# A change to a kernel

A Trainium2 kernel in raw Bass. Each change is traced through the code before it is run; then its result is given, and at the end why.

## The inputs

From the reference program:

~~~python
D_MODEL = 1024
BATCH = 1
SEQ = 512
DEPTH = 2
CHUNK = 64
Q_BLOCK = 128
N_MIXERS = 4
HEAD_DIM = 64
GW = D_MODEL // N_MIXERS
HG = GW // HEAD_DIM
CG = GW // HG
DQ = HEAD_DIM // 2
RW_DECAY_RANK = 32
RW_A_RANK = 32
RW_GATE_RANK = 64
RW_GN_EPS = 64e-5
SG_CHUNK = 128
D_FF = 2816
FFN_CONV = 3
ROPE_THETA = 10000.0
EPS = 1e-6
NEG_INF = -1e30
A_SIZES = [GW, GW, GW, RW_DECAY_RANK, RW_A_RANK, RW_GATE_RANK]
B_SIZES = [GW, GW, GW]
C_SIZES = [GW, GW]
D_SIZES = [GW, GW, GW, HG]
GROUP_COLS = [sum(A_SIZES), sum(B_SIZES), sum(C_SIZES), sum(D_SIZES)]
N_IN = sum(GROUP_COLS)
DEPTH_2 = 1
GRID_W = 64
CTX_LEN = 256
N_MIXERS_2 = 2
GLA_HEADS = 4
GLA_KDIM = D_MODEL // 2
GLA_VDIM = D_MODEL
GLA_KHEAD = GLA_KDIM // GLA_HEADS
GLA_VHEAD = GLA_VDIM // GLA_HEADS
GLA_GATE_RANK = 16
GLA_GATE_NORM = 16.0
GLA_CHUNK = 64
POOL_WINDOWS = (2, 4, 8, 16)
POOL_GROUP = D_MODEL // len(POOL_WINDOWS)
N_EXPERTS = 16
N_EXPERT_GROUPS = 4
TOP_K = 2
D_EXPERT = D_MODEL // 2
def setup_inputs(seed=0):
    out = dict(first_inputs(seed))
    for name, value in second_inputs(seed + 1).items():
        if name != "x":
            out[name + "_2"] = value
    return out
def setup_inputs(seed=0):
    import zlib
    import numpy as np
    out = dict(_drawn_inputs(seed))
    spreads = {}
    factors = {'rw_a0': 4.173,
     'rw_k_k': 22.183,
     'rw_k_a': 3.582,
     'rw_ln_g': 4.36,
     'rw_ln_b': 8.0,
     'df_lam_q1': 8.0,
     'df_lam_k1': 7.702,
     'df_lam_q2': 3.647,
     'df_lam_k2': 2.998,
     'df_q_g': 8.0,
     'df_k_g': 5.031,
     'df_sub_g': 2.764,
     'sg_b': 3.221,
     'sg_ln_g': 4.397,
     'sg_ln_b': 7.712,
     'fx_q_g': 5.176,
     'fx_k_g': 8.0,
     'ffn_conv_b': 3.388,
     'c_ctx_2': 3.059,
     'norm1_g_2': 3.927,
     'gla_b_gate_2': 2.702,
     'gla_norm_g_2': 16.006,
     'final_g_2': 8.61,
     'norm2_g_2': 8.0,
     'b_router_2': 6.357}
    for name, (base, spread) in spreads.items():
        noise = np.random.default_rng([zlib.crc32(name.encode()), seed]).standard_normal(out[name].shape)
        drawn = base * np.exp(spread * noise) if base else spread * noise
        out[name] = jnp.asarray(drawn.astype(out[name].dtype))
    for name, factor in factors.items():
        out[name] = (out[name] * factor).astype(out[name].dtype)
    return out
~~~

## The kernel

This version passes the check below. Parts that the changes do not touch are left out, as marked.

~~~python
import math
from contextlib import ExitStack, contextmanager
import numpy as np
# ... lines 4 to 9 stand in the diff
P = 128
D = 1024
KT = D // P
S = 512
# ... lines 14 to 18 left out
RING = 4
CH = 64
NCH = S // CH
E_N = 16
DE = 512
ET = DE // P
# ... lines 25 to 32 left out
        ("lam_vec", 128), ("ffn_tap", 176), ("ffn_bias", 44)]
COLS2 = [("norm1_g", 8), ("norm2_g", 8), ("final_g", 8), ("b_gate", 8), ("gla_norm_g", 2), ("b_router", 16)]
# ... lines 35 to 41 stand in the diff
    for name, width in table:
        at[name] = n
        n += width
    return at, n
C_AT, C_N = offsets(COLS)
C2_AT, C2_N = offsets(COLS2)
K_AT, K_N = offsets(CONST)
class Core:
# ... lines 50 to 57 stand in the diff
        self.y = sb("y", KT, S)
        self.ring = sb("ring", 4 * FT * P)
        self.vt = sb("vt", 4, 1024)
        self.k = sb("k", K_N)
        self.cols = sb("cols", C_N)
# ... lines 63 to 68 stand in the diff
        self.small2 = sb("small2", 256)
        self.acc = [self.y[:, 2 * i:2 * i + 2, :].rearrange("p a n -> p (a n)") for i in range(4)]
        self.acc += [self.vt[:, i, :] for i in range(2)]
        self.piece = [self.vt[:, 2 + i, :] for i in range(2)]
        self.ps = ctx.enter_context(nc.psum_tensor("ps", [P, 8, 512], F32))
    def sem(self, name):
        stack, sems = self.groups[-1]
# ... lines 76 to 81 stand in the diff
            self.groups.append((stack, []))
# ... lines 83 to 85 left out
    def const(self, name, width=None):
        at = K_AT[name]
        return self.k[:, at:at + (width or dict(CONST)[name])]
    def col(self, name, i=0, n=1):
        at = C_AT[name] + i
        return self.cols[:, at:at + n]
    def slot(self, s, size=D):
# ... lines 93 to 100 left out
class Chain:
    def __init__(self, eng, sem):
        self.eng, self.sem, self.n = eng, sem, 0
    def __call__(self, ins):
        self.n += 1
        ins.then_inc(self.sem, 1)
        self.eng.wait_ge(self.sem, self.n)
def load_constants(c):
    nc, dram = c.nc, c.dram
    loaded = c.sem("const_loaded")
    with nc.Block() as block:
        @block.sync
        def _(sp):
            sp.dma_start(c.k[:, :], dram["const"]).then_inc(loaded, 16)
            for t in range(KT):
                sp.dma_start(c.x[:, t, :], dram["xT"][t, :, :]).then_inc(loaded, 16)
            sp.wait_ge(loaded, 16 * (KT + 1))
class AdaLN:
    def __init__(self, c, name, which, width=6 * D):
        self.c, self.which, self.per_row = c, which, width // D
        self.pieces = KT * self.per_row
        self.loaded = [c.sem(f"{name}_piece_loaded{i}") for i in range(2)]
        self.used = c.sem(f"{name}_piece_used")
    def load(self, queue):
        for n in range(self.pieces):
            kt, j = divmod(n, self.per_row)
            if n >= 2:
                queue.wait_ge(self.used, n - 1)
            src = self.c.dram["ada"][bass.ds(self.which, 1), :, kt, j * D:(j + 1) * D]
            queue.dma_start(self.c.piece[n % 2], src.rearrange("a p n -> p (a n)")).then_inc(self.loaded[n % 2], 16)
    def add(self, dve, first, last):
        c, nc = self.c, self.c.nc
        for n in range(first, last):
            kt, j = divmod(n, self.per_row)
            dve.wait_ge(self.loaded[n % 2], 16 * (n // 2 + 1))
            out, cond = c.acc[j], c.cond[:, kt:kt + 1]
            if kt == 0:
                ins = nc.vector.tensor_scalar(out, c.piece[n % 2], cond, None, ALU.mult)
            else:
                dve.wait_ge(self.used, n - self.per_row + 1)
                ins = nc.vector.scalar_tensor_tensor(out, c.piece[n % 2], cond, out, ALU.mult, ALU.add)
            ins.then_inc(self.used, 1)
def load_cond(c, name, which):
    nc, dram = c.nc, c.dram
    loaded, ready = c.sem(f"{name}_cond_loaded"), c.sem(f"{name}_cond_ready")
    def scalar(act):
# ... lines 147 to 149 left out
        nc.scalar.activation(c.cond[:, :], c.small[:, 0:KT], ACT.Silu).then_inc(ready, 1)
    return scalar, ready
def adaln_finish(c, name, which, dst, width=6 * D):
    nc, dram = c.nc, c.dram
    summed, biased, loaded = c.sem(f"{name}_summed"), c.sem(f"{name}_biased"), c.sem(f"{name}_bias_loaded")
# ... lines 155 to 163 left out
                last = nc.tensor.matmul(c.ps[:, 0, t:t + 1], c.acc[t // KT][:, t % KT * P:(t % KT + 1) * P], c.const("ones", 1),
                                        start=True, stop=True)
# ... lines 166 to 172 left out
def norm_modulate(c, name, x, h, gain, scale, shift, n_tok=S, extra_act=None, extra_sp=None, tmp=None):
# ... lines 174 to 178 left out
    with nc.Block() as block:
# ... lines 180 to 187 left out
                last = nc.tensor.matmul(c.ps[:, 0, 0:n_tok], c.const("ones"), h[:, t, :], start=(t == 0),
                                        stop=(t == KT - 1))
            last.then_inc(summed, 1)
        @block.scalar
        def _(act):
# ... lines 193 to 198 left out
            nc.scalar.activation(rs, rs, ACT.Exp, scale=-0.5).then_inc(rs_ready, 1)
# ... lines 200 to 219 left out
    def __init__(self, c, name, n_tiles, weights, k_tiles=KT, size=D):
        self.c, self.n, self.weights, self.kt, self.size = c, n_tiles, weights, k_tiles, size
        assert n_tiles % RING == 0
        self.loaded = [c.sem(f"{name}_w_loaded{s}") for s in range(RING)]
        self.multiplied = c.sem(f"{name}_multiplied")
        self.emptied = c.sem(f"{name}_bank_emptied")
# ... lines 226 to 228 left out
    def load(self, sp):
        with sp.Fori(1, self.n // RING) as g:
            for s in range(RING):
                sp.wait_ge(self.multiplied, (g - 1) * RING + s + 1)
                sp.dma_start(self.c.slot(s, self.size), self.weights(g * RING + s)).then_inc(self.loaded[s], 16)
    def multiply(self, pe, rhs):
        nc, c = self.c.nc, self.c
        def tile(s, g):
            pe.wait_ge(self.loaded[s], 16 * (g + 1))
            w = c.slot(s, self.size)
            for kt in range(self.kt):
                last = nc.tensor.matmul(c.ps[:, s, :], w[:, kt * P:(kt + 1) * P], rhs(kt), start=(kt == 0),
                                        stop=(kt == self.kt - 1))
            last.then_inc(self.multiplied, 1)
# ... lines 243 to 255 left out
def residual_tiles(c, lin, dve, gate, first=0, last=KT):
# ... lines 257 to 267 left out
    at = RING * D + i * S
# ... lines 269 to 271 left out
    blocks, blocks_out = c.sem(f"{name}_v_transposed"), c.sem(f"{name}_v_copied")
# ... lines 273 to 358 left out
            nc.vector.tensor_tensor_scan(f_abs, c.const("ones", 1)[0:4, :].to_broadcast([4, S]), f_gate, 0.0, ALU.mult,
                                         ALU.add).then_inc(f_dve, 1)
# ... lines 361 to 382 left out
    turned, copied, summed = c.sem(f"{name}_turned"), c.sem(f"{name}_copied"), c.sem(f"{name}_summed")
# ... lines 384 to 480 left out
    turned, copied, summed = c.sem(f"{name}_turned"), c.sem(f"{name}_copied"), c.sem(f"{name}_summed")
# ... lines 482 to 616 left out
    gelu, loaded, mean_of, centred = (c.sem(f"{name}_{n}") for n in ("gelu", "w_loaded", "mean", "centred"))
    squared, var, rs_ready, normed = (c.sem(f"{name}_{n}") for n in ("squared", "var", "rs_ready", "normed"))
    turned, copied, mixed, out = (c.sem(f"{name}_{n}") for n in ("turned", "copied", "mixed", "out"))
# ... lines 620 to 643 left out
                last = nc.tensor.matmul(c.ps[:, 0, :], c.const("ones"), v[t], start=(t == 0), stop=(t == 1))
# ... lines 645 to 647 left out
                last = nc.tensor.matmul(c.ps[:, 1, :], c.const("ones"), sq[t], start=(t == 0), stop=(t == 1))
# ... lines 649 to 703 left out
    def __init__(self, c):
        self.c, self.used = c, 0
        self.keep = [dict(ax=self.tiles(2), xT=self.tiles(2), kaT=self.tiles(2), rT=self.tiles(2), b_tok=self.tiles(2),
                          k_tok=self.tiles(2), v_tok=self.tiles(1), r=self.tiles(1), gate=self.tiles(1),
                          bonus=self.tiles(1)) for _ in range(2)]
        self.bx, self.kx = self.tiles(2), self.tiles(2)
        at = self.used
        self.temp = [self.tiles(1) for _ in range(9)]
        self.used = at
        self.group = [[self.tiles(1) for _ in range(5)] for _ in range(2)]
        self.lora = self.c.y[:, 0, :]
        self.pt = [self.c.y[:, 1, :], self.c.p[:, IN_T - 1, :]]
        self.last_decay = c.small[:, 96:112]
    def tiles(self, n):
        c, i = self.c, self.used
        if n == 2 and i % 2:
            i += 1
        self.used = i + n
        if i < 8:
            return c.h[:, i:i + n, :].rearrange("p a n -> p (a n)")
        if i < 24:
            return c.p[:, T_B + i - 8:T_B + i - 8 + n, :].rearrange("p a n -> p (a n)")
        if i < 38:
            return scratch(c, i - 24, n)
        flat = c.vt[:, :, :].rearrange("p b n -> p (b n)")
        assert i + n <= 46
        return flat[:, (i - 38) * S:(i - 38 + n) * S]
# ... lines 731 to 763 left out
    loaded, zeroed = c.sem(f"{name}_lora_loaded"), c.sem(f"{name}_zeroed")
    lora, sig, dec, exps = (c.sem(f"{name}_{n}") for n in ("lora", "sig", "decay", "exps"))
    kk_raw, kk_sq, kk_ss, kk_cl, kk_rs = (c.sem(f"{name}_{n}") for n in ("kk_raw", "kk_sq", "kk_ss", "kk_cl", "kk_rs"))
    vx_s, v_turn, v_tok, bon_in, bon = (c.sem(f"{name}_{n}") for n in ("vx", "v_turn", "v_tok", "bon_in", "bon"))
    gate_s, chain_s, act_chain = c.sem(f"{name}_gate"), c.sem(f"{name}_dve"), c.sem(f"{name}_act")
# ... lines 769 to 876 left out
        A, B, LO, C2, E2 = w.group[g]
# ... lines 878 to 919 left out
                            last = nc.tensor.transpose(unit(bank[0], n), unit(PT, n), c.const("ident"))
# ... lines 921 to 935 left out
                    nc.tensor.transpose(unit(c.ps[:, 4 * g, :], n), w.bx[:, u * P:(u + 1) * P], c.const("ident"))
# ... lines 937 to 996 left out
    mean, cent, sq, var, rs_s, chain_s = (c.sem(f"{name}_{n}") for n in ("mean", "cent", "sq", "var", "rs", "chain"))
# ... lines 998 to 1104 left out
                chain(nc.vector.tensor_tensor(c.y[:, Y_A + q, :], y[q], w.keep[q]["gate"], ALU.mult))
# ... lines 1106 to 1108 left out
    hidden = c.sem(f"{name}_hidden")
    work = [c.y[:, s, :] for s in range(RING)]
    rounds = up.n // RING
    GATES = (1, 3)
    def tap(i, t):
        at = C_AT["ffn_tap"]
# ... lines 1115 to 1125 left out
            def tile(s, g):
                act.wait_ge(up.multiplied, g * RING + s + 1)
                nc.scalar.activation(work[s], c.ps[:, s, :], ACT.Identity, bias=tap(3, g * RING + s),
                                     scale=tap(2, g * RING + s)).then_inc(tapped, 1)
# ... lines 1130 to 1163 left out
    def __init__(self, nc):
        self.nc = nc
# ... lines 1166 to 1170 left out
    engine, body = out
# ... lines 1172 to 1191 left out
    nc, dram = c.nc, c.dram
# ... lines 1193 to 1200 left out
    mod = lambda i: c.mod[:, i * KT:(i + 1) * KT]
# ... lines 1202 to 1260 left out
        flat = lambda t: t.rearrange("p a n -> p (a n)")
        h, y, vt = flat(c.h[:, :, :]), flat(c.y[:, :, :]), flat(c.vt[:, :, :])
# ... lines 1263 to 1265 left out
        self.low = vt[:, 12 * CTX:15 * CTX]
# ... lines 1267 to 1274 left out
        self.tot, self.half, self.em, self.step = (c.small[:, 24 * i:24 * i + 24] for i in range(4))
# ... lines 1276 to 1278 left out
    of = lambda first: lambda t: c.dram["gla_in"][bass.ds(first + t, 1), :, :].rearrange("a p n -> p (a n)")
# ... lines 1280 to 1316 left out
            def tile(s, g):
                pe.wait_ge(kv.loaded[s], 16 * (g + 1))
                wt = c.slot(s)
                for x, bank, n in ((c.h, s, S), (w.ctx_h, RING + s, CTX)):
                    for kt in range(KT):
                        last = nc.tensor.matmul(c.ps[:, bank, 0:n], wt[:, kt * P:(kt + 1) * P], x[:, kt, :],
                                                start=(kt == 0), stop=(kt == KT - 1))
                last.then_inc(kv.multiplied, 1)
# ... lines 1325 to 1347 left out
    z, z_in, ln_in, soft, gate, scanned = (c.sem(f"{name}_{n}") for n in ("z", "z_in", "ln_in", "soft", "gate", "scan"))
    exps, q_done, k_done, chain_s = (c.sem(f"{name}_{n}") for n in ("exps", "q", "k", "chain"))
# ... lines 1350 to 1441 left out
def gla_scan(c, name, w, head):
    nc = c.nc
    scored, masked, update, added, state, summed = (c.sem(f"{name}_{n}") for n in
                                                    ("scored", "masked", "update", "added", "state", "summed"))
    squared, ms, rs_s, silu, chain_s = (c.sem(f"{name}_{n}") for n in ("squared", "ms", "rs", "silu", "chain"))
# ... lines 1447 to 1458 left out
    t1 = [w.cum[:, 0:S], w.cum[:, S:2 * S]]
    with nc.Block() as block:
        @block.tensor
        def _(pe):
# ... lines 1463 to 1468 left out
            def update_of(z, s):
# ... lines 1470 to 1472 left out
                if s >= 2:
                    pe.wait_ge(added, 2 * (s - 2) + z + 1)
# ... lines 1475 to 1502 left out
                last = nc.tensor.matmul(c.ps[:, 1, :], c.const("ones"), sq[j], start=(j == 0), stop=(j == 1))
            last.then_inc(ms, 1)
        @block.scalar
        def _(act):
            for j in range(2):
                r = c.p[:, w.r + 2 * head + j, :]
                nc.scalar.activation(r, r, ACT.Silu).then_inc(silu, 1)
# ... lines 1510 to 1513 left out
            nc.scalar.activation(rs, c.ps[:, 1, :], ACT.Ln, bias=c.const("eps"), scale=1.0 / (2 * P)).then_inc(rs_s, 1)
            act.wait_ge(rs_s, 1)
            nc.scalar.activation(rs, rs, ACT.Exp, scale=-0.5).then_inc(rs_s, 1)
        @block.vector
        def _(dve):
# ... lines 1519 to 1525 left out
            for s in range(STEPS - 1):
                for z in range(2):
# ... lines 1528 to 1533 left out
                    at = step_col(z, s)
                    decay = w.step[:, at:at + 1]
                    if s == 0:
                        nc.vector.tensor_copy(new, u).then_inc(added, 1)
                    else:
                        dve.wait_ge(state, n - 1)
                        nc.vector.tensor_tensor(new, u, old, ALU.add).then_inc(added, 1)
                    dve.wait_ge(added, n + 1)
# ... lines 1542 to 1544 left out
            dve.wait_ge(silu, 2)
            for j in range(2):
# ... lines 1547 to 1569 stand in the diff
            for b in range(B):
                for kt in range(KT):
# ... lines 1572 to 1591 stand in the diff
                chain(nc.vector.tensor_tensor(sel[:, b * E_N:(b + 1) * E_N], score[:, b * E_N:(b + 1) * E_N], bias,
# ... lines 1593 to 1611 left out
            for i in range(4):
                for j in range(i + 1, 4):
                    chain(nc.vector.tensor_tensor(ge, groups[:, :, i], groups[:, :, j], ALU.is_ge))
                    chain(nc.vector.tensor_tensor(wins[:, :, i], wins[:, :, i], ge, ALU.add))
                    chain(nc.vector.tensor_tensor(wins[:, :, j], wins[:, :, j], ge, ALU.subtract))
                    chain(nc.vector.tensor_scalar(wins[:, :, j], wins[:, :, j], 1.0, None, ALU.add))
# ... lines 1618 to 1746 stand in the diff
    col = lambda n, k=8: c.cols2[:, C2_AT[n]:C2_AT[n] + k]
    tmp = c.ring[:, RING * D:]
    w = Gla(c)
    with c.stages():
        ctx_loaded = c.sem("ctx_loaded")
        with nc.Block() as block:
            @block.sync
            def _(sp):
                sp.dma_start(c.cols2[:, :], dram["cols2"]).then_inc(ctx_loaded, 16)
                for t in range(KT):
                    sp.dma_start(w.ctx_x[:, t, :], dram["ctxT"][t, :, :]).then_inc(ctx_loaded, 16)
# ... lines 1758 to 1764 left out
    for head in range(4):
        with c.stages():
            gla_prepare(c, f"gla_prep{head}", w, head)
# ... lines 1768 to 1773 stand in the diff
            @block.sync
            def _(sp):
                gla_out.prefetch(sp)
# ... lines 1777 to 1787 stand in the diff
        norm_modulate(c, "final", c.x, c.h, col("final_g"), None, None, tmp=tmp)
        stored = c.sem("out_stored")
        with nc.Block() as block:
            @block.sync
            def _(sp):
                for t in range(KT):
                    sp.dma_start(dram["out"][t, :, :], c.h[:, t, :]).then_inc(stored, 16)
                sp.wait_ge(stored, 16 * KT)
def first_adaln(c, name, which, cond, dst, width):
    nc = c.nc
    cond_load, ready = load_cond(c, name, cond)
    sums = AdaLN(c, name, which, width)
# ... lines 1800 to 1809 left out
def build(nc, dram):
    with ExitStack() as ctx:
        c = Core(nc, ctx, dram)
        with c.stages():
            load_constants(c)
            first_adaln(c, "ctx_mod", 2, 3, c.ctxmod[:, :], 2 * D)
        with c.stages():
            first_adaln(c, "mod0", 0, 0, c.mod[:, :], 6 * D)
        with nc.Fori(0, L) as layer:
            with c.stages():
                block_one_layer(c, layer)
        block_two(c)
def kernel(**inputs):
    import concourse.bacc as bacc
    from concourse.bass_utils import run_bass_kernel_spmd
# ... lines 1825 to 1831 stand in the diff
    return np.ascontiguousarray(r.results[0]["out"].reshape(D, S).T).reshape(1, S, D)
def host_layout(i):
    f = np.float32
    A = {k: np.asarray(v) for k, v in i.items()}
    def tiles(w, k_tiles=None):
        K, N = w.shape
        return np.ascontiguousarray(w.reshape(K // P, P, N // P, P).transpose(2, 1, 0, 3).reshape(N // P, P, K))
    def cols(v):
        return v.reshape(-1, P).T
# ... lines 1841 to 1853 left out
    for l in range(L):
# ... lines 1855 to 1859 left out
        part = {
# ... lines 1861 to 1866 left out
            "sg_ln_b": cols(A["sg_ln_b"][l]), "fx_q_g": np.tile(A["fx_q_g"][l], 2)[:, None],
# ... lines 1868 to 1871 left out
        packed.append(np.concatenate([part[n].astype(f, copy=False) for n, _ in COLS], axis=1))
# ... lines 1873 to 1884 left out
    low = np.zeros((D, 64), f)
# ... lines 1886 to 1892 left out
    part = {"norm1_g": cols(A["norm1_g_2"][0]), "norm2_g": cols(A["norm2_g_2"][0]), "final_g": cols(A["final_g_2"]),
            "b_gate": cols(A["gla_b_gate_2"][0].reshape(-1)), "gla_norm_g": cols(A["gla_norm_g_2"][0]),
            "b_router": np.tile(A["b_router_2"][None, :], (P, 1))}
# ... lines 1896 to 1902 stand in the diff
    f = np.float32
# ... lines 1904 to 1927 left out
    k["gla_f"] = np.tile((t[None, :] >= t[:, None]).astype(f), (2, 4))
# ... lines 1929 to 1932 stand in the diff
~~~

## The check

Each version is built for the chip and then run in the instruction-level simulator with its race detector on. The run must end, and the outputs must be finite and agree with the reference within bounds. A version can fail by a data race, a semaphore race, a deadlock, NaN or inf, wrong values, a read of memory that it has not written, or a refusal by the build. The simulator fills memory that was never written with NaN and refuses most reads of bytes that still belong to an earlier tile.

## Change 1, to the kernel above

~~~diff
--- before.py
+++ after.py
@@ -4,6 +4,8 @@
 import concourse.bass as bass
 from concourse import mybir
 F32 = mybir.dt.float32
+F32R = mybir.dt.float32r
+I32 = mybir.dt.int32
 ACT = mybir.ActivationFunctionType
 ALU = mybir.AluOpType
 AXX = mybir.AxisListType.X
@@ -35,7 +37,7 @@
 CONST = [("ident", 128), ("ones", 128), ("bo64", 128), ("bo32", 128), ("perm", 128), ("cos", 512), ("sin", 512),
          ("mask_causal", 128), ("mask_chunk", 128), ("scan", 512), ("m_ld", 512), ("m_ldT", 512), ("m_loT", 512),
          ("m_kaT", 512), ("m_r", 512), ("ident4", 512), ("gla_f", 256), ("gla_b", 256), ("eps", 1), ("gn_eps", 1),
-         ("kk_shift", 1)]
+         ("kk_shift", 1), ("before", 128), ("iota", 128)]
 KK_SCALE = 2.0 ** 40
 def offsets(table):
     at, n = {}, 0
@@ -50,8 +52,11 @@
     def __init__(self, nc, ctx, dram):
         self.nc, self.ctx, self.dram = nc, ctx, dram
         self.groups = []
+        self.address = {}
         def sb(name, *shape):
-            return ctx.enter_context(nc.sbuf_tensor(name, [P, *shape], F32))
+            t = ctx.enter_context(nc.sbuf_tensor(name, [P, *shape], F32))
+            self.address[name] = nc.sbuf_base - 4 * math.prod(shape)
+            return t
         self.x = sb("x", KT, S)
         self.h = sb("h", KT, S)
         self.p = sb("p", IN_T, S)
@@ -63,6 +68,8 @@
         self.mod = sb("mod", NMOD)
         self.w2b = sb("w2b", 4, 1024)
         self.cols2 = sb("cols2", C2_N)
+        self.o_lo = ctx.enter_context(nc.sbuf_tensor("o_lo", [P, D], F32R))
+        self.numbers = ctx.enter_context(nc.sbuf_tensor("numbers", [P, 32], I32))
         self.cond = sb("cond", KT)
         self.ctxmod = sb("ctxmod", 2 * KT)
         self.small = sb("small", 128)
@@ -76,6 +83,8 @@
         s = stack.enter_context(self.nc.semaphore(name))
         sems.append(s)
         return s
+    def alias(self, name, of, at, shape, dtype):
+        return self.nc.alloc_sbuf_tensor_at(name, [P, *shape], dtype, offset=self.address[of] + 4 * at)
     @contextmanager
     def stages(self):
         with ExitStack() as stack:
@@ -1547,23 +1556,21 @@
                 gain = c.cols2[:, C2_AT["gla_norm_g"] + j:C2_AT["gla_norm_g"] + j + 1]
                 chain(nc.vector.scalar_tensor_tensor(t1[j], c.ps[:, 2 + j, :], gain, rs, ALU.mult, ALU.mult))
                 chain(nc.vector.tensor_tensor(c.y[:, 2 * head + j, :], t1[j], c.p[:, w.r + 2 * head + j, :], ALU.mult))
-def route(c, name):
+def route(c, name, m):
     nc = c.nc
-    B = S // P
-    loaded, logits, sig, gates, turned, turned_out, stored, chain_s = (
-        c.sem(f"{name}_{n}") for n in ("loaded", "logits", "sig", "gates", "turned", "turned_out", "stored", "chain"))
+    B = m.B
+    names = ("loaded", "logits", "sig", "chosen", "placed", "chain", "turned", "high", "low")
+    loaded, logits, sig, chosen_s, placed, chain_s, turned, high, low = (c.sem(f"{name}_{n}") for n in names)
     router_w = c.p[:, 0, 0:KT * E_N]
-    cell = [c.p[:, 1 + i, 0:B * E_N] for i in range(9)]
-    score, sel, rank, best_in, top, t0, t1, gs, chosen = cell
+    cell = [c.p[:, 1 + i, :] for i in range(13)]
+    score, sel, rank, best_in, top, t0, t1, gs, chosen, slot, cnt, big, num = (x[:, 0:B * E_N] for x in cell)
+    wide = c.p[:, 14, :]
     four = lambda t: t.rearrange("p (g e) -> p g e", e=4)
-    gT = c.p[0:E_N, 12, :]
     with nc.Block() as block:
         @block.sync
         def _(sp):
             sp.dma_start(router_w, c.dram["router"]).then_inc(loaded, 16)
-            sp.wait_ge(turned_out, 1)
-            sp.dma_start(c.dram["gates"], gT).then_inc(stored, 16)
-            sp.wait_ge(stored, 16)
+            sp.wait_ge(loaded, 16)
         @block.tensor
         def _(pe):
             pe.wait_ge(loaded, 16)
@@ -1572,20 +1579,42 @@
                     last = nc.tensor.matmul(c.ps[:, 0, b * E_N:(b + 1) * E_N], c.h[:, kt, b * P:(b + 1) * P],
                                             router_w[:, kt * E_N:(kt + 1) * E_N], start=(kt == 0), stop=(kt == KT - 1))
             last.then_inc(logits, 1)
-            pe.wait_ge(gates, 1)
+            for n in range(2 * B):
+                b, half = divmod(n, 2)
+                if n >= 6:
+                    pe.wait_ge(low, n - 5)
+                for i in range(4):
+                    last = nc.tensor.transpose(c.ps[:, 2 + n % 6, i * P:(i + 1) * P],
+                                               c.h[:, 4 * half + i, b * P:(b + 1) * P], c.const("ident"))
+                last.then_inc(turned, 1)
+            pe.wait_ge(chosen_s, 1)
             for b in range(B):
-                last = nc.tensor.transpose(c.ps[0:E_N, 1, b * P:(b + 1) * P], chosen[:, b * E_N:(b + 1) * E_N],
-                                           c.const("ident"))
-            last.then_inc(turned, 1)
+                at = c.ps[:, 1, b * E_N:(b + 1) * E_N]
+                for b2 in range(b + 1):
+                    lhsT = c.const("before") if b2 == b else c.const("ones")
+                    nc.tensor.matmul(at, lhsT, top[:, b2 * E_N:(b2 + 1) * E_N], start=(b2 == 0), stop=(b2 == b))
+            for b in range(B):
+                last = nc.tensor.matmul(c.ps[:, 1, B * E_N:(B + 1) * E_N], c.const("ones"),
+                                        top[:, b * E_N:(b + 1) * E_N], start=(b == 0), stop=(b == B - 1))
+            last.then_inc(placed, 1)
         @block.scalar
         def _(act):
             act.wait_ge(logits, 1)
             nc.scalar.activation(score, c.ps[:, 0, 0:B * E_N], ACT.Sigmoid).then_inc(sig, 1)
-            act.wait_ge(turned, 1)
-            nc.scalar.activation(gT, c.ps[0:E_N, 1, :], ACT.Copy).then_inc(turned_out, 1)
+            for n in range(2 * B):
+                b, half = divmod(n, 2)
+                act.wait_ge(turned, n + 1)
+                nc.scalar.activation(m.h_hi[:, b, half * S:(half + 1) * S], c.ps[:, 2 + n % 6, :], ACT.Copy
+                                     ).then_inc(high, 1)
         @block.vector
         def _(dve):
             chain = Chain(dve, chain_s)
+            for n in range(2 * B):
+                b, half = divmod(n, 2)
+                dve.wait_ge(high, n + 1)
+                cols = slice(half * S, (half + 1) * S)
+                nc.vector.tensor_tensor(m.h_lo[:, b, cols], c.ps[:, 2 + n % 6, :], m.h_hi[:, b, cols].bitcast(F32),
+                                        ALU.subtract).then_inc(low, 1)
             dve.wait_ge(sig, 1)
             bias = c.cols2[:, C2_AT["b_router"]:C2_AT["b_router"] + E_N]
             for b in range(B):
@@ -1618,129 +1647,274 @@
             chain(nc.vector.tensor_scalar(win, win, 2.5, None, ALU.is_gt))
             for e in range(4):
                 chain(nc.vector.tensor_tensor(four(top)[:, :, e], four(top)[:, :, e], win, ALU.mult))
-            chain(nc.vector.tensor_tensor(chosen, top, score, ALU.mult))
+            nc.vector.tensor_tensor(chosen, top, score, ALU.mult).then_inc(chosen_s, 1)
+            dve.wait_ge(chosen_s, 1)
+            by_token = lambda t: t.rearrange("p (b e) -> p b e", e=E_N)
             total = t1[:, 16:16 + B]
-            chain(nc.vector.tensor_reduce(total, chosen.rearrange("p (b e) -> p b e", e=E_N), AXX, ALU.add))
+            chain(nc.vector.tensor_reduce(total, by_token(chosen), AXX, ALU.add))
             chain(nc.vector.reciprocal(total, total))
             for b in range(B):
-                ins = nc.vector.tensor_scalar(chosen[:, b * E_N:(b + 1) * E_N], chosen[:, b * E_N:(b + 1) * E_N],
-                                              total[:, b:b + 1], None, ALU.mult)
-                if b < B - 1:
-                    chain(ins)
-            ins.then_inc(gates, 1)
-def experts(c, name, gain):
+                chain(nc.vector.tensor_scalar(chosen[:, b * E_N:(b + 1) * E_N], chosen[:, b * E_N:(b + 1) * E_N],
+                                              total[:, b:b + 1], None, ALU.mult))
+            dve.wait_ge(placed, 1)
+            count, blocks, ends, base = (cnt[:, i * E_N:(i + 1) * E_N] for i in range(4))
+            chain(nc.vector.tensor_copy(count, c.ps[:, 1, B * E_N:(B + 1) * E_N]))
+            chain(nc.vector.tensor_scalar(blocks, count, 0.5, None, ALU.is_gt))
+            for j in range(1, B):
+                chain(nc.vector.tensor_scalar(t0[:, 0:E_N], count, j * P + 0.5, None, ALU.is_gt))
+                chain(nc.vector.tensor_tensor(blocks, blocks, t0[:, 0:E_N], ALU.add))
+            chain(nc.vector.tensor_tensor_scan(ends, c.const("ones", E_N), blocks, 0.0, ALU.mult, ALU.add))
+            chain(nc.vector.tensor_tensor(base, ends, blocks, ALU.subtract))
+            chain(nc.vector.tensor_scalar(base, base, float(P), None, ALU.mult))
+            for b in range(B):
+                at = slice(b * E_N, (b + 1) * E_N)
+                chain(nc.vector.tensor_tensor(slot[:, at], c.ps[:, 1, at], base, ALU.add))
+            chain(nc.vector.tensor_tensor(big, slot, top, ALU.mult))
+            chain(nc.vector.tensor_reduce(m.slots[:, B:2 * B], by_token(big), AXX, ALU.max))
+            chain(nc.vector.tensor_scalar(t0, top, -65536.0, 65536.0, ALU.mult, ALU.add))
+            chain(nc.vector.tensor_tensor(big, big, t0, ALU.add))
+            chain(nc.vector.tensor_reduce(m.slots[:, 0:B], by_token(big), AXX, ALU.min))
+            for z in range(2):
+                for b in range(B):
+                    at = slice(b * E_N, (b + 1) * E_N)
+                    chain(nc.vector.tensor_scalar(t0[:, at], slot[:, at], m.slots[:, z * B + b:z * B + b + 1], None,
+                                                  ALU.is_equal))
+                chain(nc.vector.tensor_tensor(t0, t0, chosen, ALU.mult))
+                chain(nc.vector.tensor_reduce(m.weights[:, z * B:(z + 1) * B], by_token(t0), AXX, ALU.add))
+            NB = m.MAX_BLOCKS
+            cmp = wide[:, 0:NB * E_N].rearrange("p (j e) -> p j e", e=E_N)
+            j_of = c.const("iota")[:, 0:NB].unsqueeze(2).to_broadcast([P, NB, E_N])
+            chain(nc.vector.tensor_tensor(cmp, ends.unsqueeze(1).to_broadcast([P, NB, E_N]), j_of, ALU.is_le))
+            chain(nc.vector.tensor_reduce(num[:, 0:NB], cmp, AXX, ALU.add))
+            chain(nc.vector.tensor_scalar(num[:, 0:NB], num[:, 0:NB], E_N - 1.0, None, ALU.min))
+            chain(nc.vector.tensor_scalar(t0[:, 0:NB // 2], c.const("iota")[:, 0:NB // 2], 2.0, ends[:, E_N - 1:E_N],
+                                          ALU.mult, ALU.is_lt))
+            chain(nc.vector.tensor_reduce(num[:, NB:NB + 1], t0[:, 0:NB // 2], AXX, ALU.add))
+            chain(nc.vector.tensor_copy(m.numbers[:, 0:NB + 1], num[:, 0:NB + 1]))
+class Experts:
+    B = S // P
+    MAX_BLOCKS = 24
+    def __init__(self, c):
+        flat = lambda t: t.rearrange("p a n -> p (a n)")
+        p, h = flat(c.p[:, :, :]), flat(c.h[:, :, :])
+        big = KT * DE
+        self.w1 = [p[:, 0:big], c.ring[:, 0:big]]
+        self.w3 = [p[:, big:2 * big], c.ring[:, big:2 * big]]
+        self.w2 = [p[:, 2 * big:3 * big], flat(c.w2b[:, :, :])]
+        self.h_hi = c.alias("h_hi", "y", 0, [4, D], F32R)
+        self.h_lo = c.alias("h_lo", "vt", 0, [4, D], F32R)
+        self.xg, self.xgT, self.he, self.heT, self.sil = h[:, 0:D], h[:, D:2 * D], h[:, 4 * S:5 * S], h[:, 5 * S:6 * S], h[:, 6 * S:7 * S]
+        self.g1 = h[:, 7 * S:8 * S]
+        tail = 2 * big
+        self.g2 = c.ring[:, tail:tail + S]
+        self.g = c.alias("g", "ring", tail + S, [S], F32R)
+        self.gT = [c.alias(f"gT{i}", "ring", tail + (2 + i) * S, [S], F32R) for i in range(2)]
+        self.o_hi = c.alias("o_hi", "ring", tail + 4 * S, [D], F32R)
+        self.o_lo = c.o_lo
+        self.numbers = c.numbers
+        self.slots, self.weights, self.slot_w = c.small[:, 32:40], c.small[:, 40:48], c.small[:, 48:50]
+def experts(c, name, gain, m):
     nc = c.nc
-    loaded = [[c.sem(f"{name}_{n}_loaded{i}") for n in ("w1", "w3", "w2", "gate")] for i in range(2)]
-    up, up_used, silu, prod, gated, down, added = (c.sem(f"{name}_{n}") for n in
-                                                   ("up", "up_used", "silu", "prod", "gated", "down", "added"))
-    flat = lambda t: t.rearrange("p a n -> p (a n)")
-    p = flat(c.p[:, :, :])
-    big = ET * D
-    w1 = [p[:, 0:big], c.ring[:, 0:big]]
-    w3 = [p[:, big:2 * big], c.ring[:, big:2 * big]]
-    w2 = [p[:, 2 * big:3 * big], flat(c.w2b[:, :, :])]
-    gate = [c.vt[:, 0, 0:S], c.vt[:, 0, S:2 * S]]
-    sil = [c.vt[:, 1, 0:S], c.vt[:, 1, S:2 * S]]
-    he = [c.y[:, 0:4, :], c.y[:, 4:8, :]]
-    DN = 4
+    B = m.B
+    loaded = [[c.sem(f"{name}_{n}_loaded{i}") for n in ("w1", "w3", "w2")] for i in range(2)]
+    names = ("g_part", "g_ready", "slot_w", "gathered", "g_turned", "slot_w_out", "xg_out", "gT_out", "x_turned", "xT_out",
+             "up", "silu", "prod", "he_turned", "heT_out", "down", "o_hi", "o_lo", "spread", "added", "moved")
+    (g_part, g_ready, slot_w, gathered, g_turned, slot_w_out, xg_out, gT_out, x_turned, xT_out, up, silu, prod, he_turned,
+     heT_out, down, o_hi, o_lo, spread, added, moved) = (c.sem(f"{name}_{n}") for n in names)
+    SPREAD = (2, 3, 0, 1)
+    NBM = m.MAX_BLOCKS
+    cols = lambda t, n: t[:, n * P:(n + 1) * P]
+    def rounds(eng):
+        return eng.value_load(m.numbers[0:1, NBM:NBM + 1], min_val=4, max_val=NBM // 2)
+    def loop(eng, body):
+        body(0, 0, True)
+        body(1, 1, False)
+        with eng.Fori(1, rounds(eng)) as r:
+            body(0, 2 * r, False)
+            body(1, 2 * r + 1, False)
     with nc.Block() as block:
         @block.sync
         def _(sp):
-            def load(i, e, first):
+            def load(i, j, first):
+                e = sp.value_load(m.numbers[0:1, bass.ds(j, 1)] if not first else m.numbers[0:1, j:j + 1], min_val=0,
+                                  max_val=E_N - 1)
                 row = lambda t: c.dram[t][bass.ds(e, 1), :, :].rearrange("a p n -> p (a n)")
                 if not first:
-                    sp.wait_ge(up, (e - 2) * ET + ET)
-                sp.dma_start(w1[i], row("moe_gate")).then_inc(loaded[i][0], 16)
-                sp.dma_start(w3[i], row("moe_up")).then_inc(loaded[i][1], 16)
+                    sp.wait_ge(up, j - 1)
+                sp.dma_start(m.w1[i], row("moe_gate")).then_inc(loaded[i][0], 16)
+                sp.dma_start(m.w3[i], row("moe_up")).then_inc(loaded[i][1], 16)
                 if not first:
-                    sp.wait_ge(gated, (e - 2) * ET + ET)
-                sp.dma_start(gate[i], c.dram["gates"][bass.ds(e, 1), :].to_broadcast([P, S])).then_inc(loaded[i][3], 16)
-                if not first:
-                    sp.wait_ge(down, (e - 2) * KT + KT)
-                sp.dma_start(w2[i], row("moe_down")).then_inc(loaded[i][2], 16)
+                    sp.wait_ge(down, 2 * j - 2)
+                sp.dma_start(m.w2[i], row("moe_down")).then_inc(loaded[i][2], 16)
             load(0, 0, True)
             load(1, 1, True)
-            with sp.Fori(1, E_N // 2) as r:
-                for i in range(2):
-                    load(i, 2 * r + i, False)
+            with sp.Fori(1, rounds(sp)) as r:
+                load(0, 2 * r, False)
+                load(1, 2 * r + 1, False)
         @block.tensor
         def _(pe):
-            def ups(i, e, first):
-                pe.wait_ge(loaded[i][0], 16 * (e_round(e, i) + 1))
-                pe.wait_ge(loaded[i][1], 16 * (e_round(e, i) + 1))
+            def gather(j, first=False):
+                pe.wait_ge(g_ready, j + 1)
+                if not first:
+                    pe.wait_ge(heT_out, j - 1)
+                for z, g in enumerate((m.g1, m.g2)):
+                    for b in range(B):
+                        last = nc.tensor.matmul(c.ps[:, 7, 0:1], cols(g, b), m.weights[:, z * B + b:z * B + b + 1],
+                                                start=(z == 0 and b == 0), stop=(z == 1 and b == B - 1))
+                last.then_inc(slot_w, 1)
+                for half in range(2):
+                    for b in range(B):
+                        for n, part in enumerate((m.h_hi, m.h_lo)):
+                            last = nc.tensor.matmul(c.ps[:, half, :], cols(m.g, b), part[:, b, half * S:(half + 1) * S],
+                                                    start=(b == 0 and n == 0), stop=(b == B - 1 and n == 1))
+                last.then_inc(gathered, 1)
+                if not first:
+                    pe.wait_ge(gT_out, j)
+                for b in range(B):
+                    last = nc.tensor.transpose(cols(c.ps[:, 6, :], b), cols(m.g, b).bitcast(F32), c.const("ident"))
+                last.then_inc(g_turned, 1)
+            def ups(i, j, rnd, first):
+                for w in range(2):
+                    pe.wait_ge(loaded[i][w], 16 * (rnd + 1))
+                pe.wait_ge(xT_out, 2 * (j + 1))
+                if not first:
+                    pe.wait_ge(o_hi, 2 * j)
+                    pe.wait_ge(o_lo, 2 * j)
+                for w, weights in enumerate((m.w1[i], m.w3[i])):
+                    for kt in range(KT):
+                        last = nc.tensor.matmul(c.ps[:, 4 + w, :], cols(m.xgT, kt), weights[:, kt * DE:(kt + 1) * DE],
+                                                start=(kt == 0), stop=(kt == KT - 1))
+                last.then_inc(up, 1)
+            def turn_x(j):
+                pe.wait_ge(xg_out, 2 * (j + 1))
+                for kt in range(KT):
+                    last = nc.tensor.transpose(cols(c.ps[:, 2 + kt // 4, :], kt % 4), cols(m.xg, kt), c.const("ident"))
+                last.then_inc(x_turned, 1)
+            def spread_out(i, j, final=False):
+                pe.wait_ge(o_hi, 2 * (j + 1))
+                pe.wait_ge(o_lo, 2 * (j + 1))
+                pe.wait_ge(gT_out, j + 1)
+                pe.wait_ge(xT_out, 2 * (j + 2))
+                if not final:
+                    pe.wait_ge(xg_out, 2 * (j + 3))
+                for t in range(KT):
+                    if t >= len(SPREAD):
+                        pe.wait_ge(added, j * KT + t - len(SPREAD) + 1)
+                    bank = c.ps[:, SPREAD[t % len(SPREAD)], :]
+                    nc.tensor.matmul(bank, cols(m.o_hi, t), m.gT[i][:, :], start=True, stop=False)
+                    nc.tensor.matmul(bank, cols(m.o_lo, t), m.gT[i][:, :], start=False, stop=True).then_inc(spread, 1)
+            def body(i, j, first, rnd):
+                gather(j + 1, first)
+                ups(i, j, rnd, first)
+                if not first:
+                    spread_out(1 - i, j - 1)
+                pe.wait_ge(prod, j + 1)
+                pe.wait_ge(slot_w_out, j + 2)
                 for f in range(ET):
-                    if not (first and f < 2):
-                        pe.wait_ge(prod, e * ET + f - 1)
-                    for m, w in ((0, w1[i]), (1, w3[i])):
-                        for kt in range(KT):
-                            last = nc.tensor.matmul(c.ps[:, 2 * (f % 2) + m, :], w[:, f * D + kt * P:f * D + (kt + 1) * P],
-                                                    c.h[:, kt, :], start=(kt == 0), stop=(kt == KT - 1))
-                    last.then_inc(up, 1)
-            def downs(i, e, first):
-                pe.wait_ge(loaded[i][2], 16 * (e_round(e, i) + 1))
-                pe.wait_ge(gated, e * ET + ET)
-                for t in range(KT):
-                    if not (first and t < DN):
-                        pe.wait_ge(added, e * KT + t - DN + 1)
+                    last = nc.tensor.transpose(cols(c.ps[:, 7, :], f), cols(m.he, f), c.const("ident"))
+                last.then_inc(he_turned, 1)
+                if not first:
+                    pe.wait_ge(added, j * KT)
+                turn_x(j + 1)
+                pe.wait_ge(loaded[i][2], 16 * (rnd + 1))
+                pe.wait_ge(heT_out, j + 1)
+                for half in range(2):
                     for f in range(ET):
-                        last = nc.tensor.matmul(c.ps[:, 4 + t % DN, :], w2[i][:, t * DE + f * P:t * DE + (f + 1) * P],
-                                                he[i][:, f, :], start=(f == 0), stop=(f == ET - 1))
+                        last = nc.tensor.matmul(c.ps[:, 4 + half, :], cols(m.heT, f),
+                                                m.w2[i][:, f * D + half * S:f * D + (half + 1) * S], start=(f == 0),
+                                                stop=(f == ET - 1))
                     last.then_inc(down, 1)
-            def e_round(e, i):
-                return (e - i) // 2 if isinstance(e, int) else pe_round[0]
-            pe_round = [None]
-            ups(0, 0, True)
-            ups(1, 1, False)
-            downs(0, 0, True)
-            with pe.Fori(1, E_N // 2) as r:
-                pe_round[0] = r
-                ups(0, 2 * r, False)
-                pe_round[0] = r - 1
-                downs(1, 2 * r - 1, False)
-                pe_round[0] = r
-                ups(1, 2 * r + 1, False)
-                downs(0, 2 * r, False)
-            downs(1, E_N - 1, False)
+            n_rounds = rounds(pe)
+            gather(0, True)
+            turn_x(0)
+            body(0, 0, True, 0)
+            body(1, 1, False, 0)
+            with pe.Fori(1, n_rounds) as r:
+                body(0, 2 * r, False, r)
+                body(1, 2 * r + 1, False, r)
+            spread_out(1, 2 * n_rounds - 1, final=True)
         @block.scalar
         def _(act):
-            def silus(e, first):
-                for f in range(ET):
-                    act.wait_ge(up, e * ET + f + 1)
-                    if not (first and f < 2):
-                        act.wait_ge(prod, e * ET + f - 1)
-                    nc.scalar.activation(sil[f % 2], c.ps[:, 2 * (f % 2), :], ACT.Silu).then_inc(silu, 1)
-            silus(0, True)
-            silus(1, False)
-            with act.Fori(1, E_N // 2) as r:
-                silus(2 * r, False)
-                silus(2 * r + 1, False)
+            def copies(i, j, first, very_first=False):
+                act.wait_ge(slot_w, j + 1)
+                if not first:
+                    act.wait_ge(o_lo, 2 * (j - 1))
+                nc.scalar.activation(m.slot_w[:, i:i + 1], c.ps[:, 7, 0:1], ACT.Copy).then_inc(slot_w_out, 1)
+                act.wait_ge(gathered, j + 1)
+                if not very_first:
+                    act.wait_ge(x_turned, j)
+                for half in range(2):
+                    nc.scalar.activation(m.xg[:, half * S:(half + 1) * S], c.ps[:, half, :], ACT.Copy
+                                         ).then_inc(xg_out, 1)
+            def copy_gT(i, j, first):
+                act.wait_ge(g_turned, j + 1)
+                if not first:
+                    act.wait_ge(spread, (j - 1) * KT)
+                nc.scalar.activation(m.gT[i][:, :], c.ps[:, 6, :], ACT.Copy).then_inc(gT_out, 1)
+            def copy_xT(j):
+                act.wait_ge(x_turned, j + 1)
+                for half in range(2):
+                    nc.scalar.activation(m.xgT[:, half * S:(half + 1) * S], c.ps[:, 2 + half, :], ACT.Copy
+                                         ).then_inc(xT_out, 1)
+            def body(i, j, first):
+                copies(1 - i, j + 1, first)
+                act.wait_ge(up, j + 1)
+                nc.scalar.activation(m.sil, c.ps[:, 4, :], ACT.Silu).then_inc(silu, 1)
+                copy_gT(1 - i, j + 1, first)
+                act.wait_ge(he_turned, j + 1)
+                nc.scalar.activation(m.heT, c.ps[:, 7, :], ACT.Copy).then_inc(heT_out, 1)
+                copy_xT(j + 1)
+                if not first:
+                    act.wait_ge(spread, j * KT)
+                for half in range(2):
+                    act.wait_ge(down, 2 * j + half + 1)
+                    nc.scalar.activation(m.o_hi[:, half * S:(half + 1) * S], c.ps[:, 4 + half, :], ACT.Copy,
+                                         scale=m.slot_w[:, i:i + 1]).then_inc(o_hi, 1)
+            copies(0, 0, True, True)
+            copy_gT(0, 0, True)
+            copy_xT(0)
+            loop(act, body)
         @block.vector
         def _(dve):
-            def hidden(i, e, rnd, first):
-                dve.wait_ge(loaded[i][3], 16 * (rnd + 1))
+            def build(j, first=False):
                 if not first:
-                    dve.wait_ge(down, (e - 2) * KT + KT)
-                for f in range(ET):
-                    dve.wait_ge(silu, e * ET + f + 1)
-                    nc.vector.tensor_tensor(he[i][:, f, :], c.ps[:, 2 * (f % 2) + 1, :], sil[f % 2], ALU.mult
-                                            ).then_inc(prod, 1)
-                    dve.wait_ge(prod, e * ET + f + 1)
-                    nc.vector.tensor_tensor(he[i][:, f, :], he[i][:, f, :], gate[i], ALU.mult).then_inc(gated, 1)
-            def sums(e):
+                    dve.wait_ge(g_turned, j)
+                for z, g in enumerate((m.g1, m.g2)):
+                    for b in range(B):
+                        nc.vector.tensor_scalar(cols(g, b), c.const("iota"), m.slots[:, z * B + b:z * B + b + 1], None,
+                                                ALU.is_equal).then_inc(g_part, 1)
+                dve.wait_ge(g_part, 2 * B * (j + 1))
+                nc.vector.tensor_scalar(m.slots, m.slots, -float(P), None, ALU.add).then_inc(moved, 1)
+                nc.vector.tensor_tensor(m.g[:, :], m.g1, m.g2, ALU.add).then_inc(g_ready, 1)
+                dve.wait_ge(moved, j + 1)
+            def add(j):
                 for t in range(KT):
-                    dve.wait_ge(down, e * KT + t + 1)
-                    nc.vector.scalar_tensor_tensor(c.x[:, t, :], c.ps[:, 4 + t % DN, :], gain[:, t:t + 1], c.x[:, t, :],
-                                                   ALU.mult, ALU.add).then_inc(added, 1)
-            hidden(0, 0, 0, True)
-            hidden(1, 1, 0, True)
-            sums(0)
-            with dve.Fori(1, E_N // 2) as r:
-                hidden(0, 2 * r, r, False)
-                sums(2 * r - 1)
-                hidden(1, 2 * r + 1, r, False)
-                sums(2 * r)
-            sums(E_N - 1)
-            dve.wait_ge(added, E_N * KT)
+                    dve.wait_ge(spread, j * KT + t + 1)
+                    nc.vector.scalar_tensor_tensor(c.x[:, t, :], c.ps[:, SPREAD[t % len(SPREAD)], :], gain[:, t:t + 1],
+                                                   c.x[:, t, :], ALU.mult, ALU.add).then_inc(added, 1)
+            def body(i, j, first):
+                build(j + 2)
+                dve.wait_ge(silu, j + 1)
+                if not first:
+                    dve.wait_ge(he_turned, j)
+                nc.vector.tensor_tensor(m.he, c.ps[:, 5, :], m.sil, ALU.mult).then_inc(prod, 1)
+                if not first:
+                    add(j - 1)
+                for half in range(2):
+                    dve.wait_ge(o_hi, 2 * j + half + 1)
+                    at = slice(half * S, (half + 1) * S)
+                    nc.vector.scalar_tensor_tensor(m.o_lo[:, at], c.ps[:, 4 + half, :], m.slot_w[:, i:i + 1],
+                                                   m.o_hi[:, at].bitcast(F32), ALU.mult, ALU.subtract
+                                                   ).then_inc(o_lo, 1)
+            n_rounds = rounds(dve)
+            build(0, True)
+            build(1)
+            body(0, 0, True)
+            body(1, 1, False)
+            with dve.Fori(1, n_rounds) as r:
+                body(0, 2 * r, False)
+                body(1, 2 * r + 1, False)
+            add(2 * n_rounds - 1)
 def block_two(c, stop=None):
     nc, dram = c.nc, c.dram
     mod = lambda i: c.mod[:, i * KT:(i + 1) * KT]
@@ -1768,6 +1942,7 @@
             gla_scan(c, f"gla_scan{head}", w, head)
     if stop == "gla":
         return
+    moe = Experts(c)
     with c.stages():
         gla_out = Linear(c, "gla_out", KT, lambda t: dram["gla_out"][bass.ds(t, 1), :, :].rearrange("a p n -> p (a n)"))
         with nc.Block() as block:
@@ -1777,11 +1952,11 @@
         linear_stage(c, gla_out, lambda kt: c.y[:, kt, :],
                      ("vector", lambda dve: residual_tiles(c, gla_out, dve, mod(2))))
         norm_modulate(c, "b2_norm2", c.x, c.h, col("norm2_g"), mod(4), mod(3), tmp=tmp)
-        route(c, "route")
+        route(c, "route", moe)
     if stop == "route":
         return
     with c.stages():
-        experts(c, "moe", mod(5))
+        experts(c, "moe", mod(5), moe)
     if stop == "moe":
         return
     with c.stages():
@@ -1825,7 +2000,6 @@
     nc = bacc.Bacc("TRN2", target_bir_lowering=False, num_devices=1)
     arrays = {f"in_{n}": a for n, a in host_layout(inputs).items()}
     dram = {n[3:]: nc.dram_tensor(n, a.shape, F32, kind="ExternalInput").ap() for n, a in arrays.items()}
-    dram["gates"] = nc.dram_tensor("gates", (E_N, S), F32, kind="Internal").ap()
     dram["out"] = nc.dram_tensor("out", (KT, P, S), F32, kind="ExternalOutput").ap()
     build(nc, dram)
     r = run_bass_kernel_spmd(nc, [arrays], core_ids=[0])
@@ -1896,7 +2070,7 @@
     out["cols2"] = np.concatenate([part[n] for n, _ in COLS2], axis=1)
     out["router"] = np.ascontiguousarray(A["w_router_2"].reshape(KT, P, E_N).transpose(1, 0, 2).reshape(P, KT * E_N))
     def experts(w):
-        return np.stack([tiles(w[e]).transpose(1, 0, 2).reshape(P, -1) for e in range(E_N)])
+        return np.ascontiguousarray(w.reshape(E_N, -1, P, w.shape[2]).transpose(0, 2, 1, 3).reshape(E_N, P, -1))
     out["moe_gate"], out["moe_up"], out["moe_down"] = (experts(A[n][0]) for n in ("w_gate_e_2", "w_up_e_2", "w_down_e_2"))
     return out
 def constants():
@@ -1929,4 +2103,6 @@
     k["gla_b"] = np.tile((t[None, :] <= t[:, None]).astype(f), (2, 4))
     k["eps"], k["gn_eps"] = np.full((P, 1), EPS), np.full((P, 1), GN_EPS)
     k["kk_shift"] = np.full((P, 1), 0.5 * math.log(KK_SCALE))
+    k["before"] = (r < q).astype(f)
+    k["iota"] = np.tile(n[None, :], (P, 1))
     return np.concatenate([k[name].astype(f) for name, _ in CONST], axis=1)
~~~

### Trace

1. Hunks in order.
- Imports: dtypes F32R and I32.
- CONST: "before" (128 columns) and "iota" (128).
- Core: `self.address`; new `o_lo` [P,1024] F32R and `numbers` [P,32] I32; `alias`.
- `route`: no DRAM gates. PE adds 8 transpose groups in banks 2..7 and count matmuls in bank 1. ACT writes `h_hi`, DVE writes `h_lo`, then slots, weights and numbers.
- `Experts`: aliases over y, vt, ring, h, p and small.
- `experts`: gather by token block, dynamic round count, all 8 banks, 21 semaphores plus 6 load semaphores.
- block_two, kernel and host layout: `moe` object, gates tensor dropped, new weight layout, two constants.

2. Space. y is 4096 floats, exactly `h_hi` [4,1024]; vt is 4096, exactly `h_lo`. The ring holds 4*FT*P floats; FT = 2816/128 = 22 gives 11264. tail = 8192; g2 ends at 8704, g at 9216, the two gT at 10240, o_hi at 11264: an exact fit. SBUF growth is 4096 + 128 + 1024 bytes per partition. The total cannot be formed, since the widths in lines 25 to 32 are left out.

3. Route, transposes. For n = 6, bank 2 is reused behind `pe.wait_ge(low, n - 5)` = 1; for n = 7, low >= 2. DVE follows ACT on each bank through `dve.wait_ge(high, n + 1)`. Banks 0 and 1 are outside 2..7. The lines close this.

4. Route, counting. PE reads `top` after `chosen_s`, which follows the last chained write of `top`. Groups in bank 1 run one after another, so a later start clears bits only of finished groups; the Trainium skill's PSUM page says bits are cleared and data kept. DVE reads bank 1 after `placed`. Closed.

5. Route, numbers. Blocks per expert are ceil(count/128). There are 1024 assignments, so 8 to 23 blocks in all; the round number counts 2j < total over j = 0..11, giving 4 to 12, which matches `min_val=4, max_val=NBM // 2`. Expert numbers are clamped to 15. `wide` needs 24*16 = 384 of 512 columns, `num` 25 of 64, `numbers` 25 of 32. An unchosen expert whose slot equals a chosen one is cancelled by `t0 * chosen`. The definitions of r, q and n are left out, so "before" and "iota" are taken as their names say.

6. Operands. `h_hi`, `h_lo`, `g`, `gT`, `o_hi` and `o_lo` are written under F32R names before the F32R matmuls; transposes use the F32 view. Each two-tensor DVE instruction on PSUM has one PSUM input. No GpSimd or DMA touches PSUM.

7. DVE build. build(0) makes 8 g_part increments and waits 8, shifts the slots, writes g and raises g_ready to 1. build(1) waits `g_turned` >= 1, raised by PE's last use of g in gather(0). In body j, build(j+2) waits g_turned j+2, which comes from gather(j+1) at the head of PE's body j. No cycle appears.

8. PE's first trip, in issue order: gather(0, True), turn_x(0), then body(0, 0, True, 0), which begins with `gather(j + 1, first)` = gather(1, True).
- gather(0) writes bank 7 column 0, banks 0 and 1, then transposes into bank 6 and raises g_turned to 1.
- turn_x(0) waits `xg_out` >= 2.
- gather(1, True) waits only `g_ready` >= 2.
Every bank it overwrites needs the ACT read from gather(0) to be over.

9. Bank 7 in gather(1). ACT's `copies(0, 0, True, True)` issues the slot_w copy before the two xg copies. turn_x(0) has waited xg_out >= 2, and the skill's TensorE page calls the ACT queue strict FIFO. The slot_w copy also comes earlier than the wait for `gathered` on ACT. Banks 0 and 1 are covered directly by xg_out = 2.

10. Bank 6 in gather(1): has ACT read gather(0)'s transposes? The reader is `copy_gT(0, 0, True)`: wait g_turned >= 1, then `activation(m.gT[i][:, :], c.ps[:, 6, :], ACT.Copy).then_inc(gT_out, 1)`. On ACT this comes after both xg copies, so xg_out = 2 does not cover it. The protecting line in gather is `if not first: pe.wait_ge(gT_out, j)`, and first is True for j = 1. Therefore `transpose(cols(c.ps[:, 6, :], b), ...)` of gather(1) has no wait on gT_out >= 1.

11. Is there an indirect edge? g_ready = 2 comes from DVE's build(1), which waits g_turned >= 1; that is PE's own increment and says nothing of ACT. DVE has not waited on ACT before that point. PE's first wait implying gT_out is `xT_out` >= 2 in ups(0), because copy_xT(0) follows copy_gT(0) on ACT, but ups(0) is issued after gather(1). So the ACT read and the PE write of bank 6 are unordered. The slot and gather matmuls in between give ACT time, but time is not an order. The same pair is what the PSUM page describes as a bank collision when the accesses overlap.

12. Middle trips. Body 1 calls gather(2, False): heT_out >= 1 and gT_out >= 2, both right. Spread of block 0 in body 1 waits xT_out >= 4 (banks 2, 3) and xg_out >= 6 (banks 0, 1). turn_x(2) waits added >= 8, which also clears banks 0 and 1 for gather(3). The omission belongs to the first call only.

13. Other first-trip buffers. `xg` is rewritten by copies(1) after x_turned >= 1. `xgT` is rewritten after up >= 1. gT[1] is fresh in body 0. Banks 4 and 5: down waits behind prod, and ups(1) waits o_hi and o_lo >= 2. DVE reads bank 4 only after ACT's o_hi on it. These close.

14. Loads and the end. load at j = 2 waits up >= 1 and down >= 2, right for the double buffer. The final spread waits xT_out 2(N+1), met by copy_xT(N); the xg_out wait is left out there by `final`, and turn_x(N) has already waited xg_out 2(N+1), which covers ACT's last xg copies. The last add waits spread up to 8N. No hang is seen.

15. Weighing. Index arithmetic, round counts and steady-state waits hold. The one fault is certain in the dependency graph: gather(1, True) rewrites PSUM bank 6 without being ordered after ACT's copy_gT(0) read of it. It is independent of the data. A race detector that judges by ordering should report it early in the experts stage; the remaining doubt is whether it judges order or overlap in time. The forecast is a data race.

Verdict before the run: it fails with a data race (chance of passing: 20 in 100).

### Result

The version failed with a data race.

~~~text
PsumBankConflict: PSUM bank conflict (core 0): PE WRITE(ps) and the earlier Activation READ(ps) both use PSUM bank 6, partitions 0-31, and nothing orders them: the earlier instruction is Activation instruction #1073 and engine PE is only synchronized with Activation instructions through #1072.
Prior Instruction I-9476 : ACT Activation wait:S[moe_g_turned]>=1 out=[dt.float32r@gT0_8204_set:[[512, 128], [1, 512]]] in=[dt.float32@ps_set+3072:[[4096, 128], [1, 512]], 0, 1, 0] func=ActivationFunctionType.Copy  update:S[moe_gT_out]++1
Current Instruction I-9016 :  PE Matmult out=[dt.float32@ps_set+3072:[[4096, 128], [1, 128]]] in=[dt.float32@k_set:[[6275, 128], [1, 128]], dt.float32@g_8203_set:[[512, 128], [1, 128]]] start_tensor_calc=True stop_tensor_calc=True is_transpose=True tile_size=(128, 128) tile_position=(0, 0) 
~~~

## Why change 1 failed

Another version passed the same check. Against the failing version (the hunks that bear on the fault; 4 others are left out):

~~~diff
--- before.py
+++ after.py
@@ -1748,14 +1748,16 @@
                 sp.dma_start(m.w2[i], row("moe_down")).then_inc(loaded[i][2], 16)
             load(0, 0, True)
             load(1, 1, True)
-            with sp.Fori(1, rounds(sp)) as r:
+            with sp.Fori(1, more_rounds(sp) + 1) as r:
                 load(0, 2 * r, False)
                 load(1, 2 * r + 1, False)
         @block.tensor
         def _(pe):
-            def gather(j, first=False):
+            def gather(j, first=False, second=False):
                 pe.wait_ge(g_ready, j + 1)
                 if not first:
+                    pe.wait_ge(slot_w_out, j)
+                if not (first or second):
                     pe.wait_ge(heT_out, j - 1)
                 for z, g in enumerate((m.g1, m.g2)):
                     for b in range(B):
@@ -1804,7 +1806,7 @@
                     nc.tensor.matmul(bank, cols(m.o_hi, t), m.gT[i][:, :], start=True, stop=False)
                     nc.tensor.matmul(bank, cols(m.o_lo, t), m.gT[i][:, :], start=False, stop=True).then_inc(spread, 1)
             def body(i, j, first, rnd):
-                gather(j + 1, first)
+                gather(j + 1, second=first)
                 ups(i, j, rnd, first)
                 if not first:
                     spread_out(1 - i, j - 1)
~~~

The rule comes from the message, and the PSUM page of the Trainium skill agrees: a PE write and an Activation read of one bank and quadrant must be ordered.

`body(0, 0, True, 0)` calls `gather(j + 1, first)`, that is `gather(1, True)`. The guard `if not first: pe.wait_ge(gT_out, j)` is then skipped, though bank 6 already holds block 0's transposes. Their reader is `copy_gT(0, 0, True)`, issued after the two xg copies. PE's last wait on Activation was turn_x(0)'s `xg_out` >= 2. That covers the second xg copy, which fits "through #1072"; the unsynchronized #1073 is I-9476, writing gT0. I-9016 is a transpose into bank 6. `g_ready` >= 2 rests on PE's own `g_turned`, so it adds no order.

The repair passes `second=first`, leaving `first` False, so gather(1) waits `gT_out` >= 1. `second` skips only `heT_out` >= 0. This is a cure: a real edge from the reader. The added `slot_w_out` wait and the `more_rounds` rewrite do not touch this pair.

On a chip the missing order is real, and a late Activation would lose block 0's data or collide. In gather(1), 8 slot-weight and 16 gather matmuls precede the transposes, so overlap may never occur; not run.

The trace in hindsight. Steps 10 and 11 decided it: the skipped `pe.wait_ge(gT_out, j)` on bank 6, and no indirect edge before `xT_out` >= 2 in ups(0). The message confirms the pair. The recount agrees: ring end 11264, 8 to 23 blocks, 4 to 12 rounds, and block 1 as the unguarded call. Step 9's closure of bank 7 also fits, since synchronization through #1072 covers the earlier slot_w copy. Step 15's doubt about the detector is settled: it reports that "nothing orders them". Step 5 took "before" and "iota" by name, as the lines defining r, q and n are left out. Step 2 formed no space total, for the same reason; the build got through.

To carry over. When a pipelined loop body is peeled, check what each `first` flag means for the index actually passed: a prologue call before it may already have used the bank. A wait on a reader's earlier copies does not cover a later copy on the same engine.
